# Transformer trunk: LRU, gated linear attention and delta-rule mixing, then MLP

A Trainium2 kernel in Tile, and a series of changes to it. Each change is traced through the code, then its result is given.

The kernel projects 256 tokens through a list of weight jobs; each job loads a weight tile, splits it into high and low float32r parts, and accumulates three products per step in PSUM tiles, mostly of tag `mm` with its four slots. Evacuations on VectorE and ScalarE feed three branches (LRU, GLA and the delta rule), which are gated, summed into `mg`, projected, normalised and passed through a squared-ReLU MLP. Branch work is written as generators in `live`; after each job `pump` walks that list in order, with a budget of 2.0 and 2.2 for jobs of `nk == 16` and 0.6 and 1.0 otherwise. Large intermediates share one tag, `b4`, with 23 slots, and dictionaries such as `dn` and `gla` hand tiles from evacuations to generators. Tile derives the semaphores from the order in which the code writes and reads tiles.

## The inputs

The reference program's inputs, by name, type and shape:

~~~text
x: float32 [1, 256, 2048]
w_in: float32 [1, 2048, 15392]
lru_conv_w: float32 [1, 4, 1024]
lru_conv_b: float32 [1, 1024]
lru_wa: float32 [1, 16, 64, 64]
lru_ba: float32 [1, 1024]
lru_wi: float32 [1, 16, 64, 64]
lru_bi: float32 [1, 1024]
lru_lambda: float32 [1, 1024]
gla_wa2: float32 [1, 16, 512]
gla_ba2: float32 [1, 512]
gla_norm_g: float32 [1, 256]
dn_conv_w: float32 [1, 4, 3072]
dn_a_log: float32 [1, 8]
dn_dt_bias: float32 [1, 8]
dn_norm_g: float32 [1, 128]
w_branch: float32 [1, 3, 1024, 2048]
b_gate: float32 [1, 3, 2048]
w_out: float32 [1, 2048, 2048]
ln1_g: float32 [1, 2048]
ln1_b: float32 [1, 2048]
mlp_w1: float32 [1, 2048, 8192]
mlp_b1: float32 [1, 8192]
mlp_w2: float32 [1, 8192, 2048]
mlp_b2: float32 [1, 2048]
ln2_g: float32 [1, 2048]
ln2_b: float32 [1, 2048]
~~~

## The kernel

This version passes the check below. Parts that the changes do not touch are left out, as marked.

~~~python
from contextlib import ExitStack
import concourse.bass as bass
import concourse.tile as tile
from concourse import mybir
from concourse._compat import with_exitstack
F32 = mybir.dt.float32
F32R = mybir.dt.float32r
U32 = mybir.dt.uint32
AF = mybir.ActivationFunctionType
ALU = mybir.AluOpType
P = 128
D = 2048
T = 256
KT = D // P
NT = T // P
FF = 4 * D
W = D // 2
ALPHA = 2.0 ** 0.25
LN_EPS = 1e-5
NORM_EPS = 1e-6
GELU_C = 0.7978845608028654
C_LRU_W = 0
C_LRU_B = C_LRU_W + 32
C_LRU_BA = C_LRU_B + 8
C_LRU_BI = C_LRU_BA + 8
C_DN_W = C_LRU_BI + 8
C_BA2 = C_DN_W + 96
C_GLA_G = C_BA2 + 4
C_DN_G = C_GLA_G + 2
C_BG = C_DN_G + 1
# ... lines 31 to 33 left out
C_DTB = C_BB1 + 16
C_SGN = C_DTB + 1
NPAR = C_SGN + 1
K_ID = 0
K_U = 128
K_SL = 256
K_GM = 384
K_M1 = 512
K_M2 = 640
K_ONE = 768
K_SCAN = 896
NCON = K_SCAN + 256
L_LAM = 0
L_ALOG = 8
NLAT = 9
R_ALR = 0
R_B = 32
R_A = 64
@with_exitstack
def trunk_kernel(ctx, tc, xw, xtok, par, lat, con, wab, wa2, wB, wV, wBr, wO, w1, w2a, w2b, rows, out):
    nc = tc.nc
    ve, sc, te, gp = nc.vector, nc.scalar, nc.tensor, nc.gpsimd
    const = ctx.enter_context(tc.tile_pool(name="const", bufs=1))
    big = ctx.enter_context(tc.tile_pool(name="big", bufs=1))
    wp = ctx.enter_context(tc.tile_pool(name="wp", bufs=3))
    b4 = ctx.enter_context(tc.tile_pool(name="b4", bufs=23))
    sm = ctx.enter_context(tc.tile_pool(name="sm", bufs=3))
    ps = ctx.enter_context(tc.tile_pool(name="ps", bufs=4, space=bass.MemoryType.PSUM))
    dr = ctx.enter_context(tc.tile_pool(name="dr", bufs=2, space=bass.MemoryType.DRAM))
    def mm_tile(name):
        return ps.tile([P, 512], F32, tag="mm", name=name)
    def mx_tile(name):
        return ps.tile([P, 512], F32, tag="mx", name=name)
    def b4_tile(name, shape, dt=F32):
        return b4.tile(shape, dt, tag="b4", name=name)
    def t2_tile(name, shape, dt=F32):
        return sm.tile(shape, dt, tag="t2", name=name, bufs=8)
    def t1_tile(name, shape, dt=F32):
        return sm.tile(shape, dt, tag="t1", name=name, bufs=6)
    def split(raw, hi, lo):
        i1 = sc.copy(hi, raw)
        i2 = ve.tensor_tensor(lo, raw, hi.bitcast(F32), ALU.subtract)
        return i1, i2
    xh = [big.tile([P, 8, T], F32R, tag="xh", name=f"xh{i}", bufs=2) for i in range(2)]
    xl = [big.tile([P, 8, T], F32R, tag="xl", name=f"xl{i}", bufs=2) for i in range(2)]
    class Job:
        def __init__(self, src, nk, mm, evac):
            self.src, self.nk, self.mm, self.evac = src, nk, mm, evac
    def load(job):
        job.raw = wp.tile([P, job.nk, P], F32, tag="raw", name="raw")
        nc.sync.dma_start(job.raw, job.src)
    def prep(job, keep=False):
        job.hi, job.lo = [], []
        for a in range(0, job.nk, 8):
            if keep:
                hi, lo = b4_tile("hik", [P, 8, P], F32R), b4_tile("lok", [P, 8, P], F32R)
            else:
                hi = wp.tile([P, 8, P], F32R, tag="hi", name="hi")
                lo = wp.tile([P, 8, P], F32R, tag="lo", name="lo")
            split(job.raw[:, a:a + 8, :], hi, lo)
            job.hi.append(hi)
            job.lo.append(lo)
    def mmB(acc, job, rh, rl, part, start, stop):
        hi, lo = job.hi[part], job.lo[part]
        for k in range(8):
            te.matmul(acc, lhsT=hi[:, k, :], rhs=rh[:, k, :], start=start and k == 0, stop=False)
            te.matmul(acc, lhsT=hi[:, k, :], rhs=rl[:, k, :], start=False, stop=False)
        for k in range(8):
            te.matmul(acc, lhsT=lo[:, k, :], rhs=rh[:, k, :], start=False, stop=stop and k == 7)
    def jobB(src, evac, rh=None, rl=None):
        rh, rl = rh or xh, rl or xl
        job = Job(src, 8 * len(rh), None, None)
        def mm():
            acc = mm_tile("accB")
            n = len(rh)
            for i in range(n):
                mmB(acc[:, :T], job, rh[i], rl[i], i, i == 0, i == n - 1)
            evac(acc[:, :T])
        job.mm = mm
        return job
    live = []
    def pump(dve, act):
        for gen in list(live):
            while dve > 0 and act > 0:
                try:
                    c = next(gen)
                except StopIteration:
                    live.remove(gen)
                    break
                if c is None:
# ... lines 124 to 126 left out
    def finish():
        while live:
            pump(1e9, 1e9)
    G0 = 4
    acc0 = [mx_tile("acc0") for _ in range(G0)]
    raws = []
    for k in range(KT):
        raw = b4_tile("raw0", [P, T + G0 * P])
        nc.sync.dma_start(raw, xw[:, k, :])
        raws.append(raw)
    pt = const.tile([P, NPAR], F32, name="pt")
    nc.sync.dma_start(pt, par)
    for k in range(KT):
        raw = raws[k]
        h, l = t2_tile("hi0", [P, G0, P], F32R), t2_tile("lo0", [P, G0, P], F32R)
        wv = raw[:, T:].rearrange("p (g c) -> p g c", c=P)
        kh, kl = xh[k // 8][:, k % 8, :], xl[k // 8][:, k % 8, :]
        sc.copy(h, wv)
        sc.copy(kh, raw[:, :T])
        ve.tensor_tensor(kl, raw[:, :T], kh.bitcast(F32), ALU.subtract)
        ve.tensor_tensor(l, wv, h.bitcast(F32), ALU.subtract)
        for i in range(G0):
            o = acc0[i][:, :T]
            te.matmul(o, lhsT=h[:, i, :], rhs=kh, start=k == 0, stop=False)
            te.matmul(o, lhsT=h[:, i, :], rhs=kl, start=False, stop=False)
            te.matmul(o, lhsT=l[:, i, :], rhs=kh, start=False, stop=k == KT - 1)
    ct = const.tile([P, NCON], F32, name="ct")
    lt = const.tile([P, NLAT], F32, name="lt")
    wa2_sb = const.tile([16, 512], F32, name="wa2_sb")
    wab_sb = [b4_tile(f"wab{i}", [P, 8, P]) for i in range(2)]
    def load_consts():
        nc.sync.dma_start(ct, con)
        nc.sync.dma_start(lt, lat)
        nc.sync.dma_start(wa2_sb, wa2)
        ve.tensor_copy(SLr, SL)
        ve.tensor_copy(ONEr, ONE)
    def load_wab():
        for i in range(2):
            nc.sync.dma_start(wab_sb[i], wab[:, 8 * i:8 * i + 8, :])
    ident = ct[:, K_ID:K_ID + P]
    U = ct[:, K_U:K_U + P]
    SL = ct[:, K_SL:K_SL + P]
    GM = ct[:, K_GM:K_GM + P].bitcast(U32)
    M1 = ct[:, K_M1:K_M1 + P]
    M2 = ct[:, K_M2:K_M2 + P]
    ONE = ct[:, K_ONE:K_ONE + P]
    SCAN = ct[:, K_SCAN:K_SCAN + 256]
    def col(c):
        return pt[:, c:c + 1]
    SLr = const.tile([P, P], F32R, name="SLr")
    ONEr = const.tile([P, P], F32R, name="ONEr")
    eps = const.tile([P, 4], F32, name="eps")
    gp.memset(eps[:, 0:1], 4 * NORM_EPS)
    gp.memset(eps[:, 1:2], NORM_EPS)
    gp.memset(eps[:, 2:3], 512 * NORM_EPS)
    gp.memset(eps[:, 3:4], LN_EPS)
    bgh = const.tile([P, 48], F32, name="bgh")
    ve.tensor_scalar(bgh, pt[:, C_BG:C_BG + 48], 0.5, None, ALU.mult)
    g4 = const.tile([P, 3], F32, name="g4")
    ve.tensor_scalar(g4, pt[:, C_GLA_G:C_GLA_G + 3], 0.25, None, ALU.mult)
    zs = const.tile([P, T], F32, name="zs")
    gtok = const.tile([P, NT, 8], F32, name="gtok")
    btok = const.tile([P, NT, 8], F32, name="btok")
    egr0 = const.tile([P, 8], F32, name="egr0")
    egc1 = const.tile([P, 8], F32, name="egc1")
    negc1 = const.tile([P, 8], F32, name="negc1")
    sp8 = const.tile([P, 8], F32, name="sp8")
    gk = []
    def evac_small(acc):
        ve.tensor_scalar(zs, acc, col(C_DTB), col(C_SGN), ALU.add, ALU.mult)
        live.append(gen_small())
    def gen_small():
        zg = b4_tile("zg", [P, 4, T])
# ... lines 200 to 216 left out
        lw = sm.tile([P, 5, 8], F32, tag="lw", name="lw", bufs=1)
# ... lines 218 to 224 left out
        acol = sm.tile([P, 1], F32, tag="acol", name="acol", bufs=1)
        sc.activation(acol, lt[:, L_ALOG:L_ALOG + 1], AF.Exp)
        ve.tensor_copy(lw[:, 4, :], lw[:, 1, :])
        for z, e, u, r in sets:
            ve.tensor_scalar(u, e, 1.0, None, ALU.add)
            ve.scalar_tensor_tensor(e, u, 1.0, e, ALU.subtract, ALU.subtract)
        for z, e, u, r in sets:
            sc.activation(u, u, AF.Ln)
        for z, e, u, r in sets:
            sc.activation(r, u, AF.Exp, scale=-1.0)
        yield (3, 3)
        for z, e, u, r in sets[::-1]:
            ve.tensor_tensor(e, e, r, ALU.mult)
            ve.tensor_tensor(u, u, e, ALU.subtract)
            if z is not zg and z is not lz:
                ve.tensor_tensor(u, u, lw[:, 4, :], ALU.min)
            ve.scalar_tensor_tensor(z, z, 0.0, u, ALU.min, ALU.subtract)
        yield (4.5, 0)
        ve.tensor_scalar(sp8, lw[:, 0, :], 8.0, None, ALU.mult)
        gk.append(zg)
        wt = lr
        sc.activation(wt, lz, AF.Exp)
        ve.tensor_scalar(wt[R_A:R_A + 32, :], lz[R_A:R_A + 32, :], acol[R_A:R_A + 32, :], None, ALU.mult)
        yield None
        p = mx_tile("p_bg")
        for tt in range(NT):
            te.transpose(p[:, tt * P:(tt + 1) * P], wt[:, tt * P:(tt + 1) * P], ident)
        pv = p[:, :T].rearrange("p (t c) -> p t c", c=P)
        ve.tensor_copy(btok, pv[:, :, R_B:R_B + 8])
        ve.tensor_copy(gtok, pv[:, :, R_A:R_A + 8])
        yield None
        p2 = mx_tile("p_gc")
        te.matmul(p2[:, 0:8], lhsT=SL, rhs=gtok[:, 0, :], start=True, stop=True)
        te.matmul(p2[:, 8:16], lhsT=U, rhs=gtok[:, 1, :], start=True, stop=True)
        sc.activation(egr0, p2[:, 0:8], AF.Exp)
        sc.activation(egc1, p2[:, 8:16], AF.Exp)
        ve.tensor_scalar(negc1, egc1, -1.0, None, ALU.mult)
# ... lines 262 to 268 left out
        zgv = zg.rearrange("p h (c t) -> p (h c) t", t=64)
        ve.tensor_tensor(zgv, gev[:, :, 63:64].to_broadcast([P, 16, 64]), gev, ALU.subtract)
        sc.activation(zg, zg, AF.Exp, scale=1.0 / 16)
        gla["eb"], gla["enb"], gla["ekd"] = gu, gr, zg
        yield (1.2, 3)
    def to_branch(src, hi, lo):
        sc.copy(hi, src)
        ve.tensor_tensor(lo, src, hi.bitcast(F32), ALU.subtract)
    yh = {}
    yl = {}
    def y_alloc(b):
        yh[b] = [b4_tile(f"yh{b}_{i}", [P, 4, T], F32R) for i in range(2)]
        yl[b] = [b4_tile(f"yl{b}_{i}", [P, 4, T], F32R) for i in range(2)]
    lru = {}
    def conv(acc, dst, c0, bias=None):
        if bias is None:
            sc.activation(dst, acc, AF.Copy, scale=col(c0 + 3))
        else:
            sc.activation(dst, acc, AF.Identity, scale=col(c0 + 3), bias=bias)
        for s in range(1, 4):
            ve.scalar_tensor_tensor(dst[:, s:], acc[:, :T - s], col(c0 + 3 - s), dst[:, s:], ALU.mult, ALU.add)
    def evac_lru_x(k):
        def f(acc):
            if k % 4 == 0:
                lru["xc", k // 4] = b4_tile("xc", [P, 4, T])
            conv(acc, lru["xc", k // 4][:, k % 4, :], C_LRU_W + 4 * k, col(C_LRU_B + k))
        return f
    def evac_lru_y(k):
        def f(acc):
            if k % 4 == 0:
                lru["y", k // 4] = b4_tile("yb", [P, 4, T])
            sc.copy(lru["y", k // 4][:, k % 4, :], acc)
            if k % 4 == 3:
                live.append(gen_lru(k // 4))
        return f
    def gen_lru(hf):
        xc, yb = lru["xc", hf], lru["y", hf]
        R = b4_tile("lruR", [P, 4, T])
        I = b4_tile("lruI", [P, 4, T])
        A = b4_tile("lruA", [P, 4, T])
        H = b4_tile("lruH", [P, 4, T])
        yield None
        for j in range(4):
# ... lines 312 to 317 left out
            yield (0, 1)
        sc.activation(H, yb, AF.Square)
        ve.tensor_scalar(H, H, 0.044715, 1.0, ALU.mult, ALU.add)
        yield (.6, 1)
# ... lines 322 to 350 left out
    def evac_gla_q(h):
        def f(acc):
            if h == 0:
                gla["qe"] = b4_tile("qe", [P, 4, T])
            ve.scalar_tensor_tensor(gla["qe"][:, h, :], acc, P ** -0.5, gla["eb"][:, h, :], ALU.mult, ALU.mult)
        return f
    def evac_gla_k(h):
        def f(acc):
            if h == 0:
                gla["ke"] = b4_tile("ke", [P, 4, T])
                gla["kd"] = b4_tile("kd", [P, 4, T])
            ve.tensor_tensor(gla["ke"][:, h, :], acc, gla["enb"][:, h, :], ALU.mult)
            ve.tensor_tensor(gla["kd"][:, h, :], acc, gla["ekd"][:, h, :], ALU.mult)
        return f
    def silu2(acc, dst, use_act=True):
        t = t1_tile("th", [P, T])
        sc.activation(t, acc, AF.Tanh, scale=0.5)
        ve.scalar_tensor_tensor(dst, t, 1.0, acc, ALU.add, ALU.mult)
    def evac_gla_r(k):
        def f(acc):
            if k % 4 == 0:
                gla["r", k // 4] = b4_tile("rr", [P, 4, T])
            silu2(acc, gla["r", k // 4][:, k % 4, :])
            if k == 7:
                live.append(gen_gla())
        return f
    def jobs_gla_v():
        gla["v"] = {}
        accs = {}
        jobs = []
        for nh in range(2):
            for kg in range(4):
                job = Job(wV[nh, kg], 16, None, None)
                def mm(job=job, nh=nh, kg=kg):
                    if kg == 0:
                        accs[nh] = [mm_tile("accV") for _ in range(NT)]
                    for k4 in range(4):
                        k = 4 * kg + k4
                        hi = job.hi[k4 // 2].rearrange("p k c -> p (k c)")[:, (k4 % 2) * 512:(k4 % 2) * 512 + 512]
                        lo = job.lo[k4 // 2].rearrange("p k c -> p (k c)")[:, (k4 % 2) * 512:(k4 % 2) * 512 + 512]
                        for tt in range(NT):
                            sh = xh[k // 8][:, k % 8, tt * P:(tt + 1) * P]
                            sl = xl[k // 8][:, k % 8, tt * P:(tt + 1) * P]
                            te.matmul(accs[nh][tt], lhsT=sh, rhs=hi, start=k == 0, stop=False)
                            te.matmul(accs[nh][tt], lhsT=sl, rhs=hi, start=False, stop=False)
                            te.matmul(accs[nh][tt], lhsT=sh, rhs=lo, start=False, stop=k == KT - 1)
                    if kg == 3:
                        for tt in range(NT):
                            if nh == 0:
                                gla["v"][tt] = b4_tile(f"v{tt}", [P, 4, 256])
                            (sc.copy if tt else ve.tensor_copy)(
                                gla["v"][tt].rearrange("p h c -> p (h c)")[:, nh * 512:(nh + 1) * 512], accs[nh][tt])
                job.mm = mm
                jobs.append(job)
        return jobs
    def gen_gla():
        yield None
        qe, ke, kd, eb = gla["qe"], gla["ke"], gla["kd"], gla["eb"]
        ss = sm.tile([P, NT, 4], F32, tag="gss", name="gss", bufs=1)
        rs = sm.tile([P, NT, 4], F32, tag="grs", name="grs", bufs=1)
# ... lines 411 to 413 left out
        for tt in range(NT):
# ... lines 415 to 417 left out
            kt[tt] = t2_tile("kdt", [P, 4, P])
            sc.copy(kt[tt].rearrange("p h c -> p (h c)"), p)
            p = mx_tile("p_att")
            for h in range(4):
# ... lines 422 to 430 left out
        SS = [b4_tile(f"gS{c}", [P, 4, 256]) for c in range(3)]
        for hp in range(2):
            S = {c + 1: SS[c][:, 2 * hp:2 * hp + 2, :] for c in range(3)}
            for c in range(3):
# ... lines 435 to 440 left out
                for j in range(2):
                    h = 2 * hp + j
                    if c == 0:
                        sc.copy(S[1][:, j, :], p[:, j * T:(j + 1) * T])
                    else:
                        ve.scalar_tensor_tensor(S[c + 1][:, j, :], S[c][:, j, :],
                                                eb[:, h, 64 * c + 63:64 * c + 64], p[:, j * T:(j + 1) * T],
# ... lines 448 to 450 left out
        for hp in range(2):
            S = {c + 1: SS[c][:, 2 * hp:2 * hp + 2, :] for c in range(3)}
            for tt in range(NT):
# ... lines 454 to 469 left out
                for j in range(2):
                    h = 2 * hp + j
                    junk = t1_tile("junk", [P, T])
                    sc.activation(junk, p[:, j * T:(j + 1) * T], AF.Square, accum_out=ss[:, tt, h:h + 1])
                ve.tensor_copy(o[tt].rearrange("p h c -> p (h c)")[:, hp * 512:(hp + 1) * 512], p)
                yield (.6, 1)
# ... lines 476 to 489 left out
                k = 2 * h + a
                y = t1_tile("yg", [P, T])
                ve.scalar_tensor_tensor(y, p[:, a * T:(a + 1) * T], g4[:, a:a + 1], gla["r", k // 4][:, k % 4, :],
                                        ALU.mult, ALU.mult)
                to_branch(y, yh[1][k // 4][:, k % 4, :], yl[1][k // 4][:, k % 4, :])
            yield (1.8, .9)
    dn = {"qk": {}, "z": {}, "v": {}}
    def evac_dn(kind, h):
        def f(acc):
            k = {"q": 0, "k": 8, "v": 16}[kind] + h
            c = t1_tile("cv", [P, T])
            conv(acc, c, C_DN_W + 4 * k)
            if kind == "v":
                if h == 0:
                    for tt in range(NT):
                        dn["v"][tt] = b4_tile(f"dv{tt}", [P, 8, P])
                if h % 4 == 0:
                    dn["vc"] = b4_tile("vc", [P, 4, T])
                silu2(c, dn["vc"][:, h % 4, :])
                if h % 4 == 3:
                    live.append(gen_dn_v(h // 4, dn["vc"]))
            else:
                if kind == "k" and h % 2 == 0:
                    dn["qk"][h // 2] = b4_tile(f"qk{h // 2}", [P, 2, 2, T])
                silu2(c, dn["qk"][h // 2][:, h % 2, 0 if kind == "k" else 1, :])
                if kind == "q" and h % 4 == 3:
                    live.append(gen_dn_norm(h // 4))
        return f
    def gen_dn_v(g, vc):
        yield None
        for jp in range(2):
            p = mx_tile("p_v")
            for j in range(2):
                for tt in range(NT):
                    te.transpose(p[:, tt * T + j * P:tt * T + j * P + P], vc[:, 2 * jp + j, tt * P:(tt + 1) * P], ident)
            h = 4 * g + 2 * jp
            for tt in range(NT):
                sc.copy(dn["v"][tt].rearrange("p h c -> p (h c)")[:, h * P:(h + 2) * P], p[:, tt * T:(tt + 1) * T])
            yield (0, 1)
        if g == 1:
            live.append(gen_dn())
    def evac_dn_z(k):
        def f(acc):
            if k % 4 == 0:
                dn["z"][k // 4] = b4_tile("dz", [P, 4, T])
            silu2(acc, dn["z"][k // 4][:, k % 4, :])
        return f
    def gen_dn_norm(g):
        rn = {}
        sq = {}
        for h in range(4 * g, 4 * g + 4):
            v = dn["qk"][h // 2][:, h % 2, :, :].rearrange("p a t -> p (a t)")
            s = t2_tile("sq", [P, 512])
            sq[h] = t2_tile("sqh", [P, 512], F32R), t2_tile("sql", [P, 512], F32R)
            sc.activation(s, v, AF.Square)
            split(s, *sq[h])
            yield (.6, 1.3)
            if h % 2 == 0:
# ... lines 548 to 556 left out
        for hp in (2 * g, 2 * g + 1):
            sc.activation(rn[hp], rn[hp], AF.Exp, scale=-0.5)
            yield (0, 1)
            v = dn["qk"][hp].rearrange("p h a t -> p h (a t)")
            ve.tensor_tensor(v, v, rn[hp], ALU.mult)
            yield (1.1, 0)
    def gen_dn():
        def qkv(h):
            return dn["qk"][h // 2][:, h % 2, :, :]
        ss = sm.tile([P, NT, 8], F32, tag="dss", name="dss", bufs=1)
        rs = sm.tile([P, NT, 8], F32, tag="drs", name="drs", bufs=1)
        o = {}
        quad = lambda p: p.rearrange("p (h c) -> p h c", c=P)
        for tt in range(NT):
            tok = slice(tt * P, (tt + 1) * P)
            M = b4_tile("dM", [P, 8, P])
            PT = b4_tile("dPT", [P, 8, P])
            for g in range(2):
# ... lines 575 to 577 left out
                gh, gl = t2_tile("gUh", [P, 4, P], F32R), t2_tile("gUl", [P, 4, P], F32R)
                split(gu, gh, gl)
                yield (1.3, .6)
                yield None
# ... lines 582 to 584 left out
                E = t2_tile("E", [P, 4, P])
                sc.activation(E.rearrange("p h c -> p (h c)"), p, AF.Exp)
                EU = t2_tile("EU", [P, 4, P])
                gp.tensor_tensor(EU, E, U.unsqueeze(1).to_broadcast([P, 4, P]), ALU.mult)
                yield (0, .7)
                for jp in range(2):
# ... lines 591 to 601 left out
            md = dr.tile([P, 8, 32], F32, tag="md", name="md")
# ... lines 603 to 606 left out
            for b in range(4):
                nc.gpsimd.dma_start(mb[8 * b:8 * b + 8], md[32 * b:32 * b + 32].rearrange("j h i -> h j i"))
            X = b4_tile("X", [32, 32, 32])
            tmp = t1_tile("tmp", [32, 256])
            gp.memset(X, 0.0)
            gp.memset(X.rearrange("p a b -> p (a b)")[:, 0:1024:33], 1.0)
            yield None
            yield None
            for i in range(31, 0, -1):
                n = 32 - i
                tv = tmp[:, 0:i * n].rearrange("p (a b) -> p a b", b=n)
                ve.tensor_tensor(tv, mb[:, 0:i, i:i + 1].to_broadcast([32, i, n]),
                                 X[:, i:i + 1, i:32].to_broadcast([32, i, n]), ALU.mult)
                ve.tensor_tensor(X[:, 0:i, i:32], X[:, 0:i, i:32], tv, ALU.subtract)
                yield (.5, 0)
            ve.tensor_copy(mb, X.rearrange("p j c -> p c j"))
            dd = []
            for src, nm in ((X, "xd"), (mb, "xtd")):
                t = dr.tile([32, 8, 4, 32], F32, tag=nm, name=nm)
                for b in range(4):
                    nc.gpsimd.dma_start(t[:, :, b, :].rearrange("j h i -> h j i"), src[8 * b:8 * b + 8])
                dd.append(t)
            Dt = b4_tile("dD", [P, 8, P])
            DT = b4_tile("dDT", [P, 8, P])
            for t, dst in zip(dd, (Dt, DT)):
                gp.memset(dst, 0.0)
                for b in range(4):
                    r = slice(32 * b, 32 * b + 32)
                    nc.gpsimd.dma_start(dst[r, :, r], t[:, :, b, :])
            yield (1, 0)
            yield None
            yield None
            q1 = {}
            for g in range(2):
                p = mx_tile("p_i1")
                for j in range(4):
                    te.matmul(p[:, j * P:(j + 1) * P], lhsT=M[:, 4 * g + j, :], rhs=DT[:, 4 * g + j, :],
                              start=True, stop=True)
# ... lines 645 to 648 left out
            for g in range(2):
                hs = slice(4 * g, 4 * g + 4)
                p = mx_tile("p_i2")
                for j in range(4):
                    te.matmul(p[:, j * P:(j + 1) * P], lhsT=q1[g][:, j, :], rhs=Dt[:, 4 * g + j, :],
                              start=True, stop=True)
                ve.tensor_tensor(Dt[:, hs, :], Dt[:, hs, :], quad(p), ALU.subtract)
                yield (.7, 0)
            yield None
            lo_, up = slice(0, 64), slice(64, 128)
            for g in range(2):
                hs = slice(4 * g, 4 * g + 4)
                p = mx_tile("p_dt")
                for j in range(4):
                    te.transpose(p[lo_, j * P:j * P + 64], Dt[lo_, 4 * g + j, lo_], ident[lo_, lo_])
                sc.copy(DT[lo_, hs, lo_], quad(p)[lo_, :, lo_])
                yield (0, .4)
            yield None
# ... lines 667 to 677 left out
                p = mx_tile("p_i4")
                for j in range(4):
                    te.matmul(p[lo_, j * P:j * P + 64], lhsT=q1[g][up, j, lo_], rhs=Dt[up, 4 * g + j, up],
                              start=True, stop=True)
                sc.activation(Dt[lo_, hs, up], quad(p)[lo_, :, lo_], AF.Copy, scale=-1.0)
                yield (0, .4)
            vt = dn["v"][tt]
            if tt == 0:
                kg = b4_tile("kg", [P, 8, P])
                for g in range(2):
                    p = mx_tile("p_kt")
                    for j in range(4):
                        te.transpose(p[:, j * P:(j + 1) * P], qkv(4 * g + j)[:, 0, 0:P], ident)
# ... lines 691 to 693 left out
                S = b4_tile("dS", [P, 8, P])
# ... lines 695 to 726 left out
            for g in range(2):
# ... lines 728 to 733 left out
                if tt == 0:
                    sc.copy(ov, p)
                    p = mx_tile("p_S")
                    for j in range(4):
                        te.matmul(p[:, j * P:(j + 1) * P], lhsT=kg[:, 4 * g + j, :], rhs=vn[g][:, j, :],
                                  start=True, stop=True)
                    sc.copy(S[:, hs, :].rearrange("p h c -> p (h c)"), p)
                    yield (0, 1.2)
                else:
                    ve.tensor_tensor(ov, ov, p, ALU.add)
                    yield (.6, 0)
                for j in range(4):
                    h = 4 * g + j
                    junk = t1_tile("junk", [P, T])
                    sc.activation(junk[:, :P], o[tt][:, h, :], AF.Square, accum_out=ss[:, tt, h:h + 1])
                yield (0, 1.2)
        sc.activation(rs, ss, AF.Ln, scale=1.0 / P, bias=eps[:, 2:3])
        sc.activation(rs, rs, AF.Exp, scale=-0.5)
        y_alloc(2)
        for tt in range(NT):
            ve.tensor_tensor(o[tt], o[tt], rs[:, tt, :].unsqueeze(2).to_broadcast([P, 8, P]), ALU.mult)
            yield (1.1, 0)
        yield None
        for hp in range(4):
# ... lines 758 to 761 left out
            for j in range(2):
                k = 2 * hp + j
                y = t1_tile("yg", [P, T])
                ve.scalar_tensor_tensor(y, p[:, j * T:(j + 1) * T], g4[:, 2:3], dn["z"][k // 4][:, k % 4, :],
                                        ALU.mult, ALU.mult)
                to_branch(y, yh[2][k // 4][:, k % 4, :], yl[2][k // 4][:, k % 4, :])
# ... lines 768 to 770 left out
    def evac_gate(b, d):
        def f(acc):
            t = t1_tile("gate", [P, T])
            sc.activation(t, acc, AF.Tanh, scale=0.5, bias=bgh[:, b * 16 + d:b * 16 + d + 1])
            gates[b, d] = t
        return f
    gates = {}
    def evac_branch(b, d):
        def f(acc):
            i, j = d // 4, d % 4
            if b == 0 and d == 0:
                mg.extend(b4_tile(f"mg{a}", [P, 4, T]) for a in range(4))
            m = mg[i][:, j, :]
            t = gates.pop((b, d))
            if b == 0:
                ve.scalar_tensor_tensor(m, t, 1.0, acc, ALU.add, ALU.mult)
                return
            u = t1_tile("gb", [P, T])
            ve.scalar_tensor_tensor(u, t, 1.0, acc, ALU.add, ALU.mult)
            gp.tensor_tensor(m, m, u, ALU.add)
            if b == 2 and j == 3:
                mh.append(b4_tile(f"mh{i}", [P, 4, T], F32R))
                ml.append(b4_tile(f"ml{i}", [P, 4, T], F32R))
                to_branch(mg[i], mh[i], ml[i])
# ... lines 795 to 797 left out
    def jobs_out():
        accs = {}
        jobs = []
        for cb in range(4):
            for kg in range(4):
                job = Job(wO[cb, kg], 16, None, None)
                def mm(job=job, cb=cb, kg=kg):
                    pieces = [(0, 512)] if cb < 3 else [(0, 256), (256, 512)]
                    if kg == 0:
                        for a, b in pieces:
                            for tt in range(NT):
                                accs[cb, a, tt] = mm_tile("accO")
                    def one(k4, a, b, tt):
                        k = 4 * kg + k4
                        o = (k4 % 2) * 512
                        hi = job.hi[k4 // 2].rearrange("p k c -> p (k c)")[:, o + a:o + b]
                        lo = job.lo[k4 // 2].rearrange("p k c -> p (k c)")[:, o + a:o + b]
                        sh = mh[k // 4][:, k % 4, tt * P:(tt + 1) * P]
                        sl = ml[k // 4][:, k % 4, tt * P:(tt + 1) * P]
                        t = accs[cb, a, tt][:, :b - a]
                        te.matmul(t, lhsT=sh, rhs=hi, start=k == 0, stop=False)
                        te.matmul(t, lhsT=sl, rhs=hi, start=False, stop=False)
                        te.matmul(t, lhsT=sh, rhs=lo, start=False, stop=k == KT - 1)
                    def done(a, b, tt):
                        v = xt[tt, cb // 2][:, (cb % 2) * 512 + a:(cb % 2) * 512 + b]
                        ve.scalar_tensor_tensor(v, v, ALPHA, accs[cb, a, tt][:, :b - a], ALU.mult, ALU.add)
                        for c in range(a, b, 256):
                            ve.bn_stats(st[tt][:, 2 * cb + c // 256, :], v[:, c - a:c - a + 256])
                    if kg < 3:
                        for k4 in range(4):
                            for a, b in pieces:
                                for tt in range(NT):
                                    one(k4, a, b, tt)
                    else:
                        for tt in range(NT):
                            for a, b in pieces:
                                for k4 in range(4):
                                    one(k4, a, b, tt)
                                done(a, b, tt)
                job.mm = mm
                jobs.append(job)
        return jobs
    mv_ins = {}
    def norm_stats(tt):
        mv = sm.tile([P, 5], F32, tag="mv", name="mv", bufs=2)
# ... lines 843 to 846 left out
        return mv
    jobs = []
    evac_small(acc0[0][:, :T])
    for k in range(G0 - 1):
        evac_lru_x(k)(acc0[1 + k][:, :T])
    for hf in range(2):
        for k in range(4):
            if 4 * hf + k >= G0 - 1:
                jobs.append(jobB(wB[1 + 4 * hf + k], evac_lru_x(4 * hf + k)))
        for k in range(4):
            jobs.append(jobB(wB[9 + 4 * hf + k], evac_lru_y(4 * hf + k)))
    for h in range(4):
        jobs.append(jobB(wB[17 + h], evac_gla_q(h)))
    for h in range(4):
        jobs.append(jobB(wB[21 + h], evac_gla_k(h)))
    jobs += jobs_gla_v()
    for k in range(8):
        jobs.append(jobB(wB[25 + k], evac_gla_r(k)))
    for h in range(8):
        jobs.append(jobB(wB[33 + 8 + h], evac_dn("k", h)))
        jobs.append(jobB(wB[33 + h], evac_dn("q", h)))
    for h in range(8):
        jobs.append(jobB(wB[33 + 16 + h], evac_dn("v", h)))
    def job_branch(b, d):
        job = Job(wBr[b, d], 8, None, None)
        def mm():
            acc = mm_tile("accB")
            for i in range(2):
                for k in range(4):
                    te.matmul(acc[:, :T], lhsT=job.hi[0][:, 4 * i + k, :], rhs=yh[b][i][:, k, :],
                              start=i == 0 and k == 0, stop=False)
                    te.matmul(acc[:, :T], lhsT=job.hi[0][:, 4 * i + k, :], rhs=yl[b][i][:, k, :],
                              start=False, stop=False)
                    te.matmul(acc[:, :T], lhsT=job.lo[0][:, 4 * i + k, :], rhs=yh[b][i][:, k, :],
                              start=False, stop=i == 1 and k == 3)
            evac_branch(b, d)(acc[:, :T])
        job.mm = mm
        return job
    for b in range(3):
        for d in range(16):
            jobs.append(jobB(wB[65 + b * 16 + d], evac_gate(b, d)))
            jobs.append(job_branch(b, d))
        if b == 0:
            for k in range(8):
                jobs.append(jobB(wB[57 + k], evac_dn_z(k)))
    n_mix = len(jobs)
    jobs += jobs_out()
    def run_jobs(js, hooks=()):
        for i, job in enumerate(js):
            for nxt in js[i:i + 2]:
                if not hasattr(nxt, "raw"):
                    load(nxt)
                    getattr(nxt, "prep", lambda: prep(nxt))()
            if i in hooks:
                hooks[i]()
            job.mm()
            if job.nk == 16:
                pump(2.0, 2.2)
            else:
                pump(0.6, 1.0)
    def before_out():
        finish()
        dummy = sm.tile([P, 1], F32, tag="dummy", name="dummy", bufs=1)
        sc.activation(dummy, mg[3][:, 3, 0:1], AF.Sqrt, scale=0.0, bias=eps[:, 3:4])
        for tt in range(NT):
            st[tt] = sm.tile([P, 8, 6], F32, tag="bn", name="bn", bufs=2)
            for i in range(2):
                xt[tt, i] = b4_tile(f"xt{tt}{i}", [P, 1024])
                nc.sync.dma_start(xt[tt, i], xtok[tt * P:(tt + 1) * P, i * 1024:(i + 1) * 1024])
    x1h = [big.tile([P, 8, T], F32R, tag="xh", name=f"x1h{i}", bufs=2) for i in range(2)]
    x1l = [big.tile([P, 8, T], F32R, tag="xl", name=f"x1l{i}", bufs=2) for i in range(2)]
    h = []
    def evac_h(c):
        def f(acc):
            if c % 4 == 0:
                h.append(b4_tile(f"h{c // 4}", [P, 4, T]))
            t = t1_tile("hr", [P, T])
            sc.activation(t, acc, AF.Relu, bias=col(C_B1 + c))
            gp.tensor_tensor(h[c // 4][:, c % 4, :], t, t, ALU.mult)
        return f
    G = 3
    js = [jobB(w1[c], evac_h(c), x1h, x1l) for c in range(FF // P)]
    def prep_first():
        live.append(gen_first())
    def gen_first():
        for a, job in enumerate(js[:G]):
            load(job)
            job.hk, job.lk = [], []
            for i in range(2):
                n, mk = (4, t2_tile) if (a, i) == (0, 0) else (8, b4_tile)
                for c in range(8 * i, 8 * i + 8, n):
                    hi, lo = mk("hi1", [P, n, P], F32R), mk("lo1", [P, n, P], F32R)
                    split(job.raw[:, c:c + n, :], hi, lo)
                    job.hk += [hi[:, k, :] for k in range(n)]
                    job.lk += [lo[:, k, :] for k in range(n)]
                    yield (.15 * n, .12 * n)
    run_jobs(jobs, {0: load_consts, 1: load_wab, n_mix - 31: finish, n_mix: before_out, n_mix + 8: prep_first, n_mix + 15: finish})
    mv = [norm_stats(tt) for tt in range(NT)]
    acc = [mm_tile("accH") for _ in range(G)]
    for q in range(4):
        for tt in range(NT):
            v = xt[tt, q // 2][:, (q % 2) * 512:(q % 2) * 512 + 512]
            if tt == 0 and q == 0:
                ve.tensor_scalar(v, v, mv[tt][:, 0:1], mv[tt][:, 3:4], ALU.subtract, ALU.mult)
            else:
                sc.activation(v, v, AF.Identity, scale=mv[tt][:, 3:4], bias=mv[tt][:, 4:5])
        for kp in range(2):
            p = mx_tile("p_x1")
            for a in range(2):
# ... lines 956 to 959 left out
            for a in range(2):
                k = 4 * q + 2 * kp + a
                t = t1_tile("x1t", [P, T])
                if k % 4 == 3:
                    sc.activation(t, p[:, a * T:(a + 1) * T], AF.Identity, scale=col(C_G1 + k), bias=col(C_BB1 + k))
                else:
                    ve.tensor_scalar(t, p[:, a * T:(a + 1) * T], col(C_G1 + k), col(C_BB1 + k), ALU.mult, ALU.add)
                i_act, i_dve = split(t, x1h[k // 8][:, k % 8, :], x1l[k // 8][:, k % 8, :])
            for a in range(2):
                k = 4 * q + 2 * kp + a
# ... lines 970 to 982 left out
    def row(i, nm):
        t = []
        for j in range(2):
            r = b4_tile(f"{nm}{j}", [P, 1024])
            nc.gpsimd.dma_start(r, rows[i:i + 1, j * 1024:(j + 1) * 1024].to_broadcast([P, 1024]))
            t.append(r)
        return t
    def gen_res():
# ... lines 991 to 998 left out
        for tt in range(NT):
            for i in range(2):
                ve.scalar_tensor_tensor(xt[tt, i], xt[tt, i], ALPHA, b2[i], ALU.mult, ALU.add)
                yield (1.1, 0)
    live.append(gen_res())
    NK2 = FF // P
    def prep_m2(job, kper):
        prep(job, job.keep)
        job.h = {}
        n, mk = (4, b4_tile) if job.keep else (2, t2_tile)
        for k in range(job.k0, job.k0 + kper, n):
            hh, hl = mk("hh", [P, n, T], F32R), mk("hl", [P, n, T], F32R)
            split(h[k // 4][:, k % 4:k % 4 + n, :], hh, hl)
            for a in range(n):
                job.h[k + a] = hh[:, a, :], hl[:, a, :]
    NDEF = 2
    late = []
    def finals(tt, m):
        for i in range(2):
            for c in range(2):
                cs = slice(c * 512, (c + 1) * 512)
                v = xt[tt, i][:, cs]
                eng = nc.sync
                if i == 0 and c < tt:
                    sc.activation(v, v, AF.Identity, scale=m[:, 3:4], bias=m[:, 4:5])
                    gp.tensor_tensor(v, v, rb["g"][i][:, cs], ALU.mult)
                    gp.tensor_tensor(v, v, rb["b"][i][:, cs], ALU.add)
                    eng = nc.scalar
                else:
# ... lines 1028 to 1037 left out
        def done(a, b, tt):
            v = xt[tt, c0 // 1024][:, c0 % 1024 + a:c0 % 1024 + b]
            ve.tensor_tensor(v, accs[a, tt][:, :b - a], v, ALU.add)
            for c in range(c0 + a, c0 + b, 256):
                ve.bn_stats(st[tt][:, c // 256, :], xt[tt, c0 // 1024][:, c % 1024:c % 1024 + 256])
        def gen_done():
            for a, b in pieces:
                for tt in range(NT):
                    done(a, b, tt)
                    yield (1.3, 0)
# ... lines 1048 to 1052 left out
            def mm(job=job, kg=kg):
                if kg == 0:
                    for a, b in pieces:
                        for tt in range(NT):
                            accs[a, tt] = mk("accM")
                def one(kk, a, b, tt):
                    k = job.k0 + kk
                    o = kk * ncol
                    hi = job.hi[o // 1024].rearrange("p k c -> p (k c)")[:, o % 1024 + a:o % 1024 + b]
                    lo = job.lo[o // 1024].rearrange("p k c -> p (k c)")[:, o % 1024 + a:o % 1024 + b]
                    sh, sl = [t[:, tt * P:(tt + 1) * P] for t in job.h[k]]
                    t = accs[a, tt][:, :b - a]
                    te.matmul(t, lhsT=sh, rhs=hi, start=k == 0, stop=False)
                    te.matmul(t, lhsT=sl, rhs=hi, start=False, stop=False)
                    te.matmul(t, lhsT=sh, rhs=lo, start=False, stop=k == NK2 - 1)
                last = kg == NK2 // kper - 1
                if c0 + ncol == D and kg >= NK2 // kper - NDEF:
                    for a, b in pieces:
                        for kk in range(kper):
                            one(kk, a, b, 0)
                    late.append(one)
                    if last:
                        for a, b in pieces:
                            done(a, b, 0)
                        m0 = norm_stats(0)
                        for a, b in pieces:
                            for f in late:
                                for kk in range(kper):
                                    f(kk, a, b, 1)
                            done(a, b, 1)
                        m1 = norm_stats(1)
                        finals(0, m0)
                        finals(1, m1)
                    return
                for kk in range(kper):
                    for a, b in pieces:
                        for tt in range(NT):
                            one(kk, a, b, tt)
                if last:
                    live.append(gen_done())
# ... lines 1093 to 1095 left out
    def new_stats():
        for tt in range(NT):
            st[tt] = sm.tile([P, 8, 6], F32, tag="bn", name="bn", bufs=2)
# ... lines 1099 to 1109 left out
    def tiles(w):
        k, n = w.shape
        return np.ascontiguousarray(w.reshape(k // P, P, n // P, P).transpose(2, 1, 0, 3))
    def blocks(w, nk, nc_):
        k, n = w.shape
        return np.ascontiguousarray(
            w.reshape(k // P // nk, nk, P, n // nc_, nc_).transpose(3, 0, 2, 1, 4)
        ).reshape(n // nc_, k // P // nk, P, 16, P)
# ... lines 1118 to 1128 left out
    def ch(v):
        return v.reshape(-1, P).T
    def cw(v):
        return v.reshape(4, -1, P).transpose(2, 1, 0).reshape(P, -1)
    par = z((P, NPAR), np.float32)
    def put(c, v):
        par[:, c:c + v.shape[1]] = v
# ... lines 1136 to 1177 left out
def kernel(**inputs):
# ... lines 1179 to 1182 left out
    for name, a in lay_out(inputs).items():
        arrays[f"in_{name}_dram"] = a
        args[name] = nc.dram_tensor(f"in_{name}_dram", a.shape, mybir.dt.from_np(a.dtype), kind="ExternalInput").ap()
    args["out"] = nc.dram_tensor("out_0_dram", (T, D), F32, kind="ExternalOutput").ap()
# ... lines 1187 to 1191 left out
~~~

## The check

Each version is built for the chip and then run in the instruction-level simulator with its race detector on. The run must end, and the outputs must be finite and agree with the reference within bounds. A version can fail by a data race (a PSUM bank conflict among them), a semaphore race, a deadlock, NaN or inf, wrong values, a read of memory that it has not written, or a refusal by the build. The simulator fills memory that was never written with NaN and refuses most reads of bytes that still belong to an earlier tile. Tile gives a tile its slot at its first write; tiles of one tag take their slots in the order in which the code first writes them, while other ready work may be reordered; a deadlock over slots is found when the kernel is built.

## Change 1, to the kernel above

~~~diff
--- before.py
+++ after.py
@@ -560,6 +560,8 @@
             v = dn["qk"][hp].rearrange("p h a t -> p h (a t)")
             ve.tensor_tensor(v, v, rn[hp], ALU.mult)
             yield (1.1, 0)
+        if g == 1:
+            live.append(gen_dn())
     def gen_dn():
         def qkv(h):
             return dn["qk"][h // 2][:, h % 2, :, :]
@@ -610,8 +612,8 @@
             tmp = t1_tile("tmp", [32, 256])
             gp.memset(X, 0.0)
             gp.memset(X.rearrange("p a b -> p (a b)")[:, 0:1024:33], 1.0)
-            yield None
-            yield None
+            for _ in range(2):
+                yield None
             for i in range(31, 0, -1):
                 n = 32 - i
                 tv = tmp[:, 0:i * n].rearrange("p (a b) -> p a b", b=n)
~~~

The change has `gen_dn_norm` append `gen_dn()` to `live` when `g == 1`, beside the existing append in `gen_dn_v`, and writes two bare yields as a loop. Two things are to be checked: whether the `dn["v"]` tiles are written before a `gen_dn` reads them, and whether `gen_dn` is queued exactly once, so that its `b4` tiles and `y_alloc(2)` are made once.

`gen_dn_norm(1)` goes live at `evac_dn("q", 7)`, ahead of the eight `v` jobs, so its `gen_dn()` no longer follows `gen_dn_v(1)`. Only pacing, chiefly 31 steps of `yield (.5, 0)`, now puts `vt = dn["v"][tt]` after the copies. The build meets the second place first.

`gen_dn_v(1)` still ends in `live.append(gen_dn())`, so two generators run, A ahead of B. During the `evac_dn_z` jobs the 23 `b4` slots hold `mg` 4, `yh[1]` and `yl[1]` 4, `qk` 4, `dn["v"]` 2 and one `dz`: 15. A, in its second token tile, holds `M`, `PT`, `S`, `o[0]`; B holds `M`, `PT`, `mb`, `X`. That is 23, and A's load into `mb` is the 24th.

The second `dz` stands behind that `mb` in the tag's order, so z jobs 4 to 7 keep all four `mm` slots, and branches 1 and 2 never release `yh[1]` or `mg`. Both generators still need `qk` and `dn["v"]`. B's `X` leaves through `xd`, first written after A's `xd`, which needs `mb`. Nothing frees a slot: deadlock.

Verdict: it deadlocks.

Result: the version deadlocked.

~~~text
DeadlockException: Deadlock detected!
Tile mb_6795 (needed by I-6800, InstDMACopy from kernel.py::610) is waiting for a slot of tag 'b4' of pool 'b4' (bufs=23); all of that tag's slots are held by X_6104, dM_4944, dM_6441, dPT_4945, dPT_6442, dS_6092, do_6093, dv0_4085, dv1_4086, dz_6562, mb_6095, mg0_4732, mg1_4733, mg2_4734, mg3_4735, qk0_2764, qk1_3104, qk2_3449, qk3_3785, yh1_0_3294, yh1_1_3295, yl1_0_3296, yl1_1_3297.
Tile accB_7103 (needed by I-7104, InstMatmult from kernel.py::99) is waiting for a slot of tag 'mm' of pool 'ps' (bufs=4); all of that tag's slots are held by accB_6826, accB_6897, accB_6967, accB_7037.
[cut]
~~~

## Change 2, to the kernel above

~~~diff
--- before.py
+++ after.py
@@ -141,10 +141,12 @@
         h, l = t2_tile("hi0", [P, G0, P], F32R), t2_tile("lo0", [P, G0, P], F32R)
         wv = raw[:, T:].rearrange("p (g c) -> p g c", c=P)
         kh, kl = xh[k // 8][:, k % 8, :], xl[k // 8][:, k % 8, :]
-        sc.copy(h, wv)
-        sc.copy(kh, raw[:, :T])
-        ve.tensor_tensor(kl, raw[:, :T], kh.bitcast(F32), ALU.subtract)
-        ve.tensor_tensor(l, wv, h.bitcast(F32), ALU.subtract)
+        split(raw[:, :T], kh, kl)
+        if k == 0:
+            split(wv[:, 0:1], h[:, 0:1], l[:, 0:1])
+            split(wv[:, 1:], h[:, 1:], l[:, 1:])
+        else:
+            split(wv, h, l)
         for i in range(G0):
             o = acc0[i][:, :T]
             te.matmul(o, lhsT=h[:, i, :], rhs=kh, start=k == 0, stop=False)
@@ -228,6 +230,7 @@
         for z, e, u, r in sets:
             ve.tensor_scalar(u, e, 1.0, None, ALU.add)
             ve.scalar_tensor_tensor(e, u, 1.0, e, ALU.subtract, ALU.subtract)
+        yield (2, 1)
         for z, e, u, r in sets:
             sc.activation(u, u, AF.Ln)
         for z, e, u, r in sets:
~~~

The change replaces the opening copies and subtractions with `split` calls, in two pieces for `k == 0`, and adds a `yield (2, 1)` in `gen_small`. Two things are to be checked: whether the pieces of `h` and `l` cover everything the `acc0` matmuls read, and whether `gen_small` still writes `sp8` and the `gla` factors before their readers are issued.

`split` issues `sc.copy(hi, raw)` and then the `ALU.subtract` into `lo`, the two operations that stood there. `h` and `l` are `[P, 4, P]`. At `k == 0` the slices `0:1` and `1:` write group 0 and groups 1 to 3; for the other 15 values of `k` one call writes all four. The matmuls read `h[:, i, :]` and `l[:, i, :]` for `i` from 0 to 3, and `kh`, `kl` come whole from `split(raw[:, :T], kh, kl)`. Every part read has a writer ahead of it.

`gen_small` is first in `live`. `yield (2, 1)`, `yield (3, 3)` and `yield (4.5, 0)` each use up the 2.0 of `pump(2.0, 2.2)`, so `gen_lru`, queued later, gets no turn between them, and `sp8` is written before the `yield None` that follows. `evac_gla_q(0)` looks up `gla["eb"]` behind 13 jobs (1 + 4 + 4 + 4), hence 13 pumps. The printed stops number six; the new one costs a single pump, and the `gla` keys are set ahead of the last.

Verdict: it passes the check.

Result: the version passed the check.

## Change 3, on top of change 2

~~~diff
--- before.py
+++ after.py
@@ -132,7 +132,9 @@
     raws = []
     for k in range(KT):
         raw = b4_tile("raw0", [P, T + G0 * P])
-        nc.sync.dma_start(raw, xw[:, k, :])
+        for c in ((0, T + P, T + G0 * P) if k == 0 else (0, T + G0 * P))[:-1]:
+            e = T + P if k == 0 and c == 0 else T + G0 * P
+            nc.sync.dma_start(raw[:, c:e], xw[:, k, c:e])
         raws.append(raw)
     pt = const.tile([P, NPAR], F32, name="pt")
     nc.sync.dma_start(pt, par)
@@ -235,14 +237,14 @@
             sc.activation(u, u, AF.Ln)
         for z, e, u, r in sets:
             sc.activation(r, u, AF.Exp, scale=-1.0)
-        yield (3, 3)
+        yield (0, 2)
         for z, e, u, r in sets[::-1]:
             ve.tensor_tensor(e, e, r, ALU.mult)
             ve.tensor_tensor(u, u, e, ALU.subtract)
             if z is not zg and z is not lz:
                 ve.tensor_tensor(u, u, lw[:, 4, :], ALU.min)
             ve.scalar_tensor_tensor(z, z, 0.0, u, ALU.min, ALU.subtract)
-        yield (4.5, 0)
+            yield (1.5, 0)
         ve.tensor_scalar(sp8, lw[:, 0, :], 8.0, None, ALU.mult)
         gk.append(zg)
         wt = lr
@@ -255,6 +257,7 @@
         pv = p[:, :T].rearrange("p (t c) -> p t c", c=P)
         ve.tensor_copy(btok, pv[:, :, R_B:R_B + 8])
         ve.tensor_copy(gtok, pv[:, :, R_A:R_A + 8])
+        yield None
         yield None
         p2 = mx_tile("p_gc")
         te.matmul(p2[:, 0:8], lhsT=SL, rhs=gtok[:, 0, :], start=True, stop=True)
@@ -496,7 +499,7 @@
                                         ALU.mult, ALU.mult)
                 to_branch(y, yh[1][k // 4][:, k % 4, :], yl[1][k // 4][:, k % 4, :])
             yield (1.8, .9)
-    dn = {"qk": {}, "z": {}, "v": {}}
+    dn = {"qk": {}, "z": {}, "v": {}, "nv": 0}
     def evac_dn(kind, h):
         def f(acc):
             k = {"q": 0, "k": 8, "v": 16}[kind] + h
@@ -529,8 +532,7 @@
             for tt in range(NT):
                 sc.copy(dn["v"][tt].rearrange("p h c -> p (h c)")[:, h * P:(h + 2) * P], p[:, tt * T:(tt + 1) * T])
             yield (0, 1)
-        if g == 1:
-            live.append(gen_dn())
+        dn["nv"] = g + 1
     def evac_dn_z(k):
         def f(acc):
             if k % 4 == 0:
@@ -563,6 +565,8 @@
             v = dn["qk"][hp].rearrange("p h a t -> p h (a t)")
             ve.tensor_tensor(v, v, rn[hp], ALU.mult)
             yield (1.1, 0)
+        if g == 1:
+            live.append(gen_dn())
     def gen_dn():
         def qkv(h):
             return dn["qk"][h // 2][:, h % 2, :, :]
@@ -613,15 +617,15 @@
             tmp = t1_tile("tmp", [32, 256])
             gp.memset(X, 0.0)
             gp.memset(X.rearrange("p a b -> p (a b)")[:, 0:1024:33], 1.0)
-            yield None
-            yield None
+            for _ in range(2):
+                yield None
             for i in range(31, 0, -1):
                 n = 32 - i
                 tv = tmp[:, 0:i * n].rearrange("p (a b) -> p a b", b=n)
                 ve.tensor_tensor(tv, mb[:, 0:i, i:i + 1].to_broadcast([32, i, n]),
                                  X[:, i:i + 1, i:32].to_broadcast([32, i, n]), ALU.mult)
                 ve.tensor_tensor(X[:, 0:i, i:32], X[:, 0:i, i:32], tv, ALU.subtract)
-                yield (.5, 0)
+                yield (.65, 0)
             ve.tensor_copy(mb, X.rearrange("p j c -> p c j"))
             dd = []
             for src, nm in ((X, "xd"), (mb, "xtd")):
@@ -637,8 +641,8 @@
                     r = slice(32 * b, 32 * b + 32)
                     nc.gpsimd.dma_start(dst[r, :, r], t[:, :, b, :])
             yield (1, 0)
-            yield None
-            yield None
+            for _ in range(2):
+                yield None
             q1 = {}
             for g in range(2):
                 p = mx_tile("p_i1")
@@ -684,6 +688,8 @@
                               start=True, stop=True)
                 sc.activation(Dt[lo_, hs, up], quad(p)[lo_, :, lo_], AF.Copy, scale=-1.0)
                 yield (0, .4)
+            while dn["nv"] < 2:
+                yield None
             vt = dn["v"][tt]
             if tt == 0:
                 kg = b4_tile("kg", [P, 8, P])
@@ -750,6 +756,8 @@
                     junk = t1_tile("junk", [P, T])
                     sc.activation(junk[:, :P], o[tt][:, h, :], AF.Square, accum_out=ss[:, tt, h:h + 1])
                 yield (0, 1.2)
+        while 1 not in dn["z"]:
+            yield None
         sc.activation(rs, ss, AF.Ln, scale=1.0 / P, bias=eps[:, 2:3])
         sc.activation(rs, rs, AF.Exp, scale=-0.5)
         y_alloc(2)
@@ -858,6 +866,11 @@
                 jobs.append(jobB(wB[1 + 4 * hf + k], evac_lru_x(4 * hf + k)))
         for k in range(4):
             jobs.append(jobB(wB[9 + 4 * hf + k], evac_lru_y(4 * hf + k)))
+    for h in range(8):
+        jobs.append(jobB(wB[33 + 8 + h], evac_dn("k", h)))
+        jobs.append(jobB(wB[33 + h], evac_dn("q", h)))
+    for h in range(8):
+        jobs.append(jobB(wB[33 + 16 + h], evac_dn("v", h)))
     for h in range(4):
         jobs.append(jobB(wB[17 + h], evac_gla_q(h)))
     for h in range(4):
@@ -925,7 +938,7 @@
                 h.append(b4_tile(f"h{c // 4}", [P, 4, T]))
             t = t1_tile("hr", [P, T])
             sc.activation(t, acc, AF.Relu, bias=col(C_B1 + c))
-            gp.tensor_tensor(h[c // 4][:, c % 4, :], t, t, ALU.mult)
+            sc.activation(h[c // 4][:, c % 4, :], t, AF.Square)
         return f
     G = 3
     js = [jobB(w1[c], evac_h(c), x1h, x1l) for c in range(FF // P)]
@@ -949,7 +962,7 @@
     for q in range(4):
         for tt in range(NT):
             v = xt[tt, q // 2][:, (q % 2) * 512:(q % 2) * 512 + 512]
-            if tt == 0 and q == 0:
+            if q == 0:
                 ve.tensor_scalar(v, v, mv[tt][:, 0:1], mv[tt][:, 3:4], ALU.subtract, ALU.mult)
             else:
                 sc.activation(v, v, AF.Identity, scale=mv[tt][:, 3:4], bias=mv[tt][:, 4:5])
~~~

The change inserts `evac_dn` jobs after the LRU jobs, starts `gen_dn` from `gen_dn_norm` with waits on `dn["nv"]` and `dn["z"]`, re-spaces yields, and squares `h` on ScalarE. Two things are to be checked: whether each `evac_dn` job stands once in `jobs`, so that `gen_dn` is queued once, and whether the `dn["v"]` and `dn["z"]` columns are written before `gen_dn` reads them.

The inserted block appends 24 `evac_dn` jobs after the LRU jobs, and the block after `evac_gla_r` still appends the same 24. Every `evac_dn` runs twice, `dn["qk"]` gets four further `b4` tiles, and a second `gen_dn` is queued.

`dn["nv"]` keeps the value 2 from the first pass until the second `gen_dn_v(0)` sets it to 1, so until then `while dn["nv"] < 2` says nothing about the `dn["v"]` tiles of the second. The `dn["z"]` guard lies after both token tiles. The build breaks before either matters.

While the repeated `k` and `q` jobs run, the first `gen_dn` is in its second token tile with `M`, `PT`, `S`, `o[0]` and `Dt`: 5. GLA holds `qe`, `v` 2, `r` 2, two attention tiles and `gS0` to `gS2`: 10. The new `qk` take 4, `yh[0]` and `yl[0]` 4: 23 of 23. `gp.memset(dst, 0.0)` on `DT` needs the 24th. The five wait for matmuls reading `DT`; the ten for GLA output tiles behind it; `qk` for `gen_dn`; `yh[0]` for branch 0, whose `mg` tiles stand behind `DT` with four `mm` slots. No slot returns: deadlock.

Verdict: it deadlocks.

Result: the version deadlocked.

~~~text
DeadlockException: Deadlock detected!
Tile dDT_5804 (needed by I-5810, InstMemset from kernel.py::639) is waiting for a slot of tag 'b4' of pool 'b4' (bufs=23); all of that tag's slots are held by att_4913, att_5100, dD_5803, dM_4729, dPT_4730, dS_4424, do_4425, gS0_5174, gS1_5175, gS2_5176, qe_3227, qk0_4801, qk1_5170, qk2_5481, qk3_5782, rr_4171, rr_4485, v0_3917, v1_3919, yh0_0_1383, yh0_1_1384, yl0_0_1385, yl0_1_1386.
Tile accB_6489 (needed by I-6490, InstMatmult from kernel.py::99) is waiting for a slot of tag 'mm' of pool 'ps' (bufs=4); all of that tag's slots are held by accB_6093, accB_6199, accB_6292, accB_6385.
[cut]
~~~

## Change 4, on top of change 2

~~~diff
--- before.py
+++ after.py
@@ -132,7 +132,9 @@
     raws = []
     for k in range(KT):
         raw = b4_tile("raw0", [P, T + G0 * P])
-        nc.sync.dma_start(raw, xw[:, k, :])
+        for c in ((0, T + P, T + G0 * P) if k == 0 else (0, T + G0 * P))[:-1]:
+            e = T + P if k == 0 and c == 0 else T + G0 * P
+            nc.sync.dma_start(raw[:, c:e], xw[:, k, c:e])
         raws.append(raw)
     pt = const.tile([P, NPAR], F32, name="pt")
     nc.sync.dma_start(pt, par)
@@ -230,7 +232,6 @@
         for z, e, u, r in sets:
             ve.tensor_scalar(u, e, 1.0, None, ALU.add)
             ve.scalar_tensor_tensor(e, u, 1.0, e, ALU.subtract, ALU.subtract)
-        yield (2, 1)
         for z, e, u, r in sets:
             sc.activation(u, u, AF.Ln)
         for z, e, u, r in sets:
@@ -255,6 +256,7 @@
         pv = p[:, :T].rearrange("p (t c) -> p t c", c=P)
         ve.tensor_copy(btok, pv[:, :, R_B:R_B + 8])
         ve.tensor_copy(gtok, pv[:, :, R_A:R_A + 8])
+        yield None
         yield None
         p2 = mx_tile("p_gc")
         te.matmul(p2[:, 0:8], lhsT=SL, rhs=gtok[:, 0, :], start=True, stop=True)
@@ -613,8 +615,8 @@
             tmp = t1_tile("tmp", [32, 256])
             gp.memset(X, 0.0)
             gp.memset(X.rearrange("p a b -> p (a b)")[:, 0:1024:33], 1.0)
-            yield None
-            yield None
+            for _ in range(4):
+                yield None
             for i in range(31, 0, -1):
                 n = 32 - i
                 tv = tmp[:, 0:i * n].rearrange("p (a b) -> p a b", b=n)
@@ -637,8 +639,8 @@
                     r = slice(32 * b, 32 * b + 32)
                     nc.gpsimd.dma_start(dst[r, :, r], t[:, :, b, :])
             yield (1, 0)
-            yield None
-            yield None
+            for _ in range(4):
+                yield None
             q1 = {}
             for g in range(2):
                 p = mx_tile("p_i1")
@@ -750,6 +752,8 @@
                     junk = t1_tile("junk", [P, T])
                     sc.activation(junk[:, :P], o[tt][:, h, :], AF.Square, accum_out=ss[:, tt, h:h + 1])
                 yield (0, 1.2)
+        while 1 not in dn["z"]:
+            yield None
         sc.activation(rs, ss, AF.Ln, scale=1.0 / P, bias=eps[:, 2:3])
         sc.activation(rs, rs, AF.Exp, scale=-0.5)
         y_alloc(2)
@@ -858,6 +862,11 @@
                 jobs.append(jobB(wB[1 + 4 * hf + k], evac_lru_x(4 * hf + k)))
         for k in range(4):
             jobs.append(jobB(wB[9 + 4 * hf + k], evac_lru_y(4 * hf + k)))
+    for h in range(8):
+        jobs.append(jobB(wB[33 + 8 + h], evac_dn("k", h)))
+        jobs.append(jobB(wB[33 + h], evac_dn("q", h)))
+    for h in range(8):
+        jobs.append(jobB(wB[33 + 16 + h], evac_dn("v", h)))
     for h in range(4):
         jobs.append(jobB(wB[17 + h], evac_gla_q(h)))
     for h in range(4):
@@ -925,7 +934,7 @@
                 h.append(b4_tile(f"h{c // 4}", [P, 4, T]))
             t = t1_tile("hr", [P, T])
             sc.activation(t, acc, AF.Relu, bias=col(C_B1 + c))
-            gp.tensor_tensor(h[c // 4][:, c % 4, :], t, t, ALU.mult)
+            sc.activation(h[c // 4][:, c % 4, :], t, AF.Square)
         return f
     G = 3
     js = [jobB(w1[c], evac_h(c), x1h, x1l) for c in range(FF // P)]
@@ -949,7 +958,7 @@
     for q in range(4):
         for tt in range(NT):
             v = xt[tt, q // 2][:, (q % 2) * 512:(q % 2) * 512 + 512]
-            if tt == 0 and q == 0:
+            if q == 0:
                 ve.tensor_scalar(v, v, mv[tt][:, 0:1], mv[tt][:, 3:4], ALU.subtract, ALU.mult)
             else:
                 sc.activation(v, v, AF.Identity, scale=mv[tt][:, 3:4], bias=mv[tt][:, 4:5])
~~~

The change splits the first `xw` load, inserts `evac_dn` jobs after the LRU jobs, alters yields, makes `gen_dn` wait on `dn["z"]`, and squares `h` on ScalarE. Two things are to be checked: whether all `dn["z"]` columns `gen_dn` reads after its wait are written by then, and whether `jobs` holds each `evac_dn` job once, so that `dn["qk"]` and `dn["v"]` are produced once.

`evac_dn_z(4)` sets key 1 of `dn["z"]` when it opens the tile, and the next three jobs write columns 5 to 7; `while 1 not in dn["z"]` tests only the key. That guard stands after both token tiles of `gen_dn`, and the break comes inside them.

The new block adds 24 `evac_dn` jobs and the old block stays, so each runs twice. On the second pass `evac_dn("k", h)` replaces `dn["qk"][h // 2]` at even `h`, and four jobs then fill that tile quarter by quarter. The first `gen_dn` is still live: 24 GLA jobs give 24 pumps between the passes, while 12 printed `yield None` and 31 `yield (.5, 0)`, four to a pump, cost at least 19 per token tile, 38 for two.

`qkv(h)` looks the entry up at each call, so `gen_dn` gets a new `qk` tile with quarters unwritten. No write orders that read, and those bytes still belong to the tile that held the slot before and gave it up after its own last access. The read is refused; a chip would mix stale and unnormalised heads.

Verdict: it reads memory that it has not written, or goes out of bounds.

Result: the version read memory that it had not written, or went out of bounds.

~~~text
RuntimeError: Attempt to read data for sbuf tensor qk1_5088 (id: 591) accessed memory that's potentially conflicting with
  - qk1_1765 (line 68, id: 211)
~~~
